# A change to a kernel

A Trainium2 kernel in Tile. Each change is traced through the code before it is run; then its result is given, and at the end why.

## The inputs

From the reference program:

~~~python
D_MODEL = 1024
BATCH = 1
SEQ = 512
DEPTH = 1
HEAD_DIM = 64
N_HEADS = 8
N_KV_HEADS = 2
GROUP = N_HEADS // N_KV_HEADS
WINDOW = 128
BLOCK = 128
ATTN_SCALE = HEAD_DIM ** -0.5
ATTN_WIDTH = N_HEADS * HEAD_DIM
KV_WIDTH = N_KV_HEADS * HEAD_DIM
CONV_GROUPS = 8
CONV_WIDTH = CONV_GROUPS * 64
CONV_K = 3
IN_WIDTH = ATTN_WIDTH + 2 * KV_WIDTH + 3 * CONV_WIDTH + 2 * D_MODEL
D_FF = 2816
FFN_CONV_K = 3
NORM_EPS = 1e-5
DEPTH_2 = 2
CHUNK = 64
MIX_WIDTH = D_MODEL
ATT_HEADS = 8
ATT_HEAD_DIM = 64
ATT_WIDTH = ATT_HEADS * ATT_HEAD_DIM
LEFT_CHUNKS = 8
BAND = (LEFT_CHUNKS + 1) * CHUNK
REL_CLIP = 256
RET_HEADS = 4
RET_HEAD_DIM = 128
RET_WIDTH = RET_HEADS * RET_HEAD_DIM
SPLIT_WIDTHS = (ATT_WIDTH, ATT_WIDTH, ATT_WIDTH, ATT_WIDTH,
                RET_WIDTH, RET_WIDTH, RET_WIDTH, RET_WIDTH)
IN_WIDTH_2 = sum(SPLIT_WIDTHS)
EPS = 1e-6
ROPE_BASE = 10000.0
NEG_INF = -1e30
_drawn_inputs = setup_inputs
def setup_inputs(seed=0):
    out = dict(first_inputs(seed))
    for name, value in second_inputs(seed + 1).items():
        if name != "x":
            out[name + "_2"] = value
    return out
def setup_inputs(seed=0):
    import zlib
    import numpy as np
    out = dict(_drawn_inputs(seed))
    spreads = {}
    factors = {'sinks': 7.599, 'ffn_norm': 2.922, 'rel_bias_2': 8.0, 'final_gain_2': 2.867}
    for name, (base, spread) in spreads.items():
        noise = np.random.default_rng([zlib.crc32(name.encode()), seed]).standard_normal(out[name].shape)
        drawn = base * np.exp(spread * noise) if base else spread * noise
        out[name] = __import__('jax').numpy.asarray(drawn.astype(out[name].dtype))
    for name, factor in factors.items():
        out[name] = (out[name] * factor).astype(out[name].dtype)
    return out
~~~

## The kernel

This version passes the check below. Parts that the changes do not touch are left out, as marked.

~~~python
from contextlib import ExitStack
import concourse.bass as bass
import concourse.tile as tile
from concourse import mybir
from concourse._compat import with_exitstack
from concourse.masks import make_identity
F32 = mybir.dt.float32
F32R = mybir.dt.float32r
I32 = mybir.dt.int32
AF = mybir.ActivationFunctionType
ALU = mybir.AluOpType
PSUM = bass.MemoryType.PSUM
P = 128
S = 512
NS = S // P
D = 1024
KD = D // P
HD = 64
GH = 4
# ... lines 20 to 22 left out
NEG = -1e30
EPS1 = 1e-5
EPS2 = 1e-6
LAYERS = 2
AH = 8
RH = 4
C_BIN = 0
C_G1 = C_BIN + 34
C_GF = C_G1 + KD
C_GL = C_GF + KD
# ... lines 33 to 35 left out
C_SINK = C_FW + 3 * 2 * NFF
C_FREQ = C_SINK + 8
# ... lines 38 to 59 left out
WID_K = (512, 384, 256, 128)
@with_exitstack
def block_kernel(ctx, tc, x, par, w_in, w_ab, w_cb, w_out, w_up, w_down, pos, w_in2, w_out2,
                 rel, fgain, mask, decay, out):
    nc = tc.nc
    V, A, T, G = nc.vector, nc.scalar, nc.tensor, nc.gpsimd
    cpool = ctx.enter_context(tc.tile_pool(name="cpool", bufs=1))
    wraw = ctx.enter_context(tc.tile_pool(name="wraw", bufs=3))
# ... lines 68 to 74 stand in the diff
    ps_sc = ctx.enter_context(tc.tile_pool(name="ps_sc", bufs=2, space=PSUM))
    ps_tp = ctx.enter_context(tc.tile_pool(name="ps_tp", bufs=1, space=PSUM))
    ps_pv = ctx.enter_context(tc.tile_pool(name="ps_pv", bufs=1, space=PSUM))
    def f32(ap):
        return ap.bitcast(F32)
    def hltile(name, dt=F32R, shape=(P, S)):
        return hl.tile(list(shape), dt, tag="hl", name=name)
    def wktile(name, shape=(P, S), dt=F32):
        return wk.tile(list(shape), dt, tag="wk", name=name)
    def mmtile():
        return ps_mm.tile([P, S], F32, tag="mm", name="mm")
    def sctile():
        return ps_sc.tile([P, S], F32, tag="sc", name="sc")
    def tptile():
        return ps_tp.tile([P, S], F32, tag="tp", name="tp")
    def pvtile():
        return ps_pv.tile([P, S], F32, tag="pv", name="pv")
    plan = []
    def plan_nk(w, k0, nk, n0, nn):
        plan.append((w, k0, nk, n0, nn))
    def plan_pair(w, n0, ks=((0, 4), (4, 8)), kbase=0, nn=256):
        for a, b in ks:
            plan_nk(w, kbase + a, b - a, n0, nn)
    PROJ1 = [("cc", 10), ("cx", 14), ("cb", 6), ("cc", 12), ("cx", 16), ("cb", 8)]
    GATES = [("ga", 18 + 2 * i) for i in range(4)] + [("gc", 26 + 2 * i) for i in range(4)]
    FF_K = {12: ((0, 4), (4, 8), (8, 12)), 10: ((0, 4), (4, 8), (8, 10))}
    for t in (0, 2, 4):
        plan_pair(w_in, t * P)
    for _, t in PROJ1:
        plan_pair(w_in, t * P)
    for _, t in GATES:
        plan_pair(w_in, t * P)
    for i in range(4):
        plan_pair(w_cb, i * 256, ((0, 4),))
    for i in range(4):
        plan_pair(w_ab, i * 256, ((0, 4),))
    for i in range(4):
        plan_pair(w_out, i * 256)
    for f0, f1 in HALVES:
        for j in range(f0, f1, 2):
            plan_pair(w_up, j * P)
            plan_pair(w_up, DFF + j * P)
        for i in range(4):
# ... lines 118 to 131 stand in the diff
            plan_nk(w, 0, 8, (20 + h) * P, P)
        for i in (28, 30):
            plan_pair(w, i * P)
        if l < LAYERS - 1:
            for i in range(4):
# ... lines 137 to 144 stand in the diff
    def load_to(n):
        while state["load"] < min(n, len(plan)):
            i = state["load"]
            w, k0, nk, n0, nn = plan[i]
            t = wraw.tile([P, nk, nn], F32, tag="raw", name="raw")
            nc.sync.dma_start(
                out=t, in_=w[k0 * P:(k0 + nk) * P, n0:n0 + nn].rearrange("(k p) n -> p k n", p=P)
            )
            raw_t[i] = t
            state["load"] += 1
    def split_to(n):
        while state["split"] < min(n, len(plan)):
            i = state["split"]
# ... lines 158 to 163 stand in the diff
            V.tensor_tensor(lo, t, f32(hi), op=ALU.subtract)
            split_t[i] = (hi, lo)
            state["split"] += 1
    def next_chunk(w, k0, n0):
        i = state["use"]
        assert plan[i][0] is w and plan[i][1] == k0 and plan[i][3] == n0, (i, plan[i][1:], k0, n0)
        split_to(i + 1 + SPLIT_AHEAD)
        load_to(i + 1 + LOAD_AHEAD)
        state["use"] += 1
        return split_t.pop(i)
    side = []
    def tick(n=1):
        for _ in range(n):
            while side:
                try:
                    next(side[0])
                    break
                except StopIteration:
                    side.pop(0)
    def drain_side():
        while side:
            tick()
    def mm3(ps, wt, n, kk, xs, first, last):
        hi, lo = wt
        for c, k in enumerate(kk):
            xh, xl = xs[k]
# ... lines 190 to 193 left out
    def proj_pair(w, n0, xs, evac, ks=((0, 4), (4, 8)), kbase=0):
        pss = [mmtile(), mmtile()]
        for c, (a, b) in enumerate(ks):
            wt = next_chunk(w, kbase + a, n0)
            for n in range(2):
                mm3(pss[n], wt, n, range(a, b), xs, c == 0, c == len(ks) - 1)
                if c == len(ks) - 1:
                    evac(n, pss[n])
                tick()
    def proj_one(w, n0, xs, evac):
        ps = mmtile()
        wt = next_chunk(w, 0, n0)
        hi, lo = wt
        for a in (0, 4):
            mm3(ps, (hi[:, a:a + 4], lo[:, a:a + 4]), 0, range(a, a + 4), xs, a == 0, a == 4)
# ... lines 209 to 211 left out
    def proj_tok(w, n0, xs, evac):
        pss = [mmtile() for _ in range(NS)]
        for k0 in range(0, KD, 2):
            hi, lo = next_chunk(w, k0, n0)
            for s in range(NS):
                ps = pss[s]
                for c in range(2):
                    k = k0 + c
                    xh, xl = xs[k]
                    a, b = xh[:, s * P:(s + 1) * P], xl[:, s * P:(s + 1) * P]
                    T.matmul(ps, lhsT=a, rhs=hi[:, c, :], start=k == 0, stop=False)
                    T.matmul(ps, lhsT=a, rhs=lo[:, c, :], start=False, stop=False)
                    T.matmul(ps, lhsT=b, rhs=hi[:, c, :], start=False, stop=k == KD - 1)
                if k0 == KD - 2:
# ... lines 226 to 247 stand in the diff
    G.memset(ones, 1.0)
    nsink = cpool.tile([P, 8], F32, name="nsink")
    mask_s = cpool.tile([P, 256], F32, name="mask_s")
    nc.scalar.dma_start(out=mask_s, in_=mask)
    def col(c, n=1):
        return par_s[:, c:c + n]
    def sum_squares(ssq, k, h, scale=1.0):
        if k == 0:
            A.activation(ssq, h, AF.Square, scale=scale)
        else:
# ... lines 258 to 305 stand in the diff
        xl = hltile("xl")
        A.activation(xh, xps[k], AF.Copy, scale=col(C_G1 + k))
# ... lines 308 to 316 stand in the diff
    KH, KL = {}, {}
    def dup_split(u, b, rows, names):
# ... lines 319 to 326 stand in the diff
            V.tensor_tensor(u, ps, R, op=ALU.mult)
            for e in range(2):
                r0, r1 = (0, 64) if e == 0 else (64, 0)
                q = hltile("qs")
                A.activation(q[r0:r0 + 64], u[r0:r0 + 64], AF.Identity, bias=b[r0:r0 + 64])
                V.scalar_tensor_tensor(q[r1:r1 + 64], u[r0:r0 + 64], b[r0:r0 + 64], f32(q[r0:r0 + 64]),
                                       op0=ALU.add, op1=ALU.subtract)
                QS[2 * t + e] = q
        return go
    def stack_k(u, b, key):
        for e in range(2):
            r0, r1 = (0, 64) if e == 0 else (64, 0)
            kh = hltile("kh")
            kl = hltile("kl")
            for r in (r0, r1):
                if b is None:
                    A.activation(kh[r:r + 64], u[r0:r0 + 64], AF.Copy)
                else:
                    A.activation(kh[r:r + 64], u[r0:r0 + 64], AF.Identity, bias=b[r0:r0 + 64])
# ... lines 346 to 353 left out
    def evac_kv1(n, ps):
        b = col(C_BIN + 4 + n)
        u = wktile("u")
        V.tensor_tensor(u, ps, R, op=ALU.mult)
# ... lines 358 to 361 left out
        A.activation(vt, u, AF.Identity, bias=b)
        tp = tptile()
        for s in range(NS):
            T.transpose(tp[:, s * P:(s + 1) * P], vt[:, s * P:(s + 1) * P], ident)
        for s in range(NS):
            src = tp[:, s * P:(s + 1) * P].rearrange("p (g d) -> p g d", d=HD)
# ... lines 368 to 371 left out
    def attention1():
        for g in range(2):
            for a in (2 * g, 2 * g + 1):
                attF[a] = hltile("attF", dt=F32)
            for n in range(NS):
                k0 = max(n - 1, 0)
                nk = n - k0 + 1
# ... lines 379 to 399 left out
                sums = sm.tile([P, GH], F32, tag="sums", name="sums")
                A.activation(es, es, AF.Exp)
                for j in range(GH):
                    A.activation(st[:, j, 0:w], st[:, j, 0:w], AF.Exp, bias=ngm[:, j:j + 1],
                                 accum_out=sums[:, j:j + 1])
# ... lines 405 to 411 left out
                for kk in range(nk):
                    tp = tptile()
# ... lines 414 to 441 left out
        A.activation(dst, u, AF.Copy, scale=col(base + 2 * stride + c))
# ... lines 443 to 446 left out
    def evac_conv(kind, t0):
        def go(n, ps):
            t = t0 + n
            b = col(C_BIN + t)
            u = hltile("cu", dt=F32)
            V.tensor_tensor(u, ps, R, op=ALU.mult)
            if kind == "cc":
                ccu[t - 10] = u
            elif kind == "cx":
                i = t - 14
                A.activation(u, u, AF.Identity, bias=b)
                c = ccu.pop(i)
                V.scalar_tensor_tensor(c, c, col(C_BIN + 10 + i), u, op0=ALU.add, op1=ALU.mult)
                taps(u, c, i, C_CW, 4)
                cvt[i] = u
            else:
                i = t - 6
                y = cvt.pop(i)
                V.scalar_tensor_tensor(y, u, b, y, op0=ALU.add, op1=ALU.mult)
                conv[i] = split_act(y, "cv")
        return go
    gate = {}
    def evac_gate(t0):
        def go(n, ps):
# ... lines 471 to 477 stand in the diff
        proj_pair(w_in, p * P, xn, evac_q1(p))
    proj_pair(w_in, 4 * P, xn, evac_kv1)
    side.append(attention1())
    for kind, t in PROJ1:
        proj_pair(w_in, t * P, xn, evac_conv(kind, t))
    drain_side()
    for kind, t in GATES:
        proj_pair(w_in, t * P, xn, evac_gate(t))
    merged = [None] * KD
# ... lines 487 to 501 stand in the diff
    for i in range(4):
        proj_pair(w_ab, i * 256, att1, evac_abranch(2 * i), ks=((0, 4),))
    def residual(gains, xs, also=None):
        def mk(t0):
            def go(n, ps):
# ... lines 507 to 534 stand in the diff
            taps(y, u, j + (NFF if is_val else 0), C_FW, 2 * NFF)
            if not is_val:
                A.activation(y, y, AF.Silu)
                gact[j] = y
            else:
                ga = gact.pop(j)
                V.tensor_tensor(ga, ga, y, op=ALU.mult)
                gff[j] = split_act(ga, "gf")
        return go
    hn2 = [None] * KD
    ev2 = residual(gl2, hn2, C_GL)
    ev1 = residual(None, None)
    for f0, f1 in HALVES:
# ... lines 548 to 617 stand in the diff
                src = ps[:, g * 256:(g + 1) * 256].rearrange("p (h d) -> p h d", d=HD)
                A.activation(t[:, :, 0, :], src, AF.Copy, scale=Rc[:, s:s + 1])
                V.scalar_tensor_tensor(t[:, :, 1, :], src, Rc[:, s:s + 1], f32(t[:, :, 0, :]),
                                       op0=ALU.mult, op1=ALU.subtract)
                VV[s, g] = t
# ... lines 623 to 634 stand in the diff
            def go(ps):
                u = wktile("u")
                V.tensor_tensor(u, ps, R, op=ALU.mult)
                stack_k(u, None, 2 * p)
# ... lines 639 to 645 stand in the diff
                T.matmul(o, lhsT=q[:, i * P:(i + 1) * P], rhs=kh[:, 0:WID_Q[i]], start=True, stop=False)
                T.matmul(o, lhsT=q[:, i * P:(i + 1) * P], rhs=kl[:, 0:WID_Q[i]], start=False, stop=True)
            def bias_max(o, i):
                V.tensor_tensor_reduce(
                    out=st[:, OFF_Q[i]:OFF_Q[i] + WID_Q[i]], in0=o, in1=tb[:, S - WID_Q[i]:S], scale=1.0,
                    scalar=-3e38, op0=ALU.add, op1=ALU.max, accum_out=mx[:, i:i + 1],
                )
            b0, b1 = sctile(), sctile()
            score(b0[:, 0:128], 0)
            score(b0[:, 128:512], 2)
            score(b1, 3)
            bias_max(b0[:, 0:128], 0)
            bias_max(b0[:, 128:512], 2)
            bias_max(b1, 3)
            yield
# ... lines 661 to 668 stand in the diff
            for i in range(NS):
                sl = st[:, OFF_Q[i]:OFF_Q[i] + WID_Q[i]]
                A.activation(sl, sl, AF.Exp, bias=ngm[:, i:i + 1], accum_out=sums[:, i:i + 1])
            rs = sm.tile([P, NS], F32, tag="rs", name="rs")
            V.reciprocal(rs, sums)
            for i in range(NS):
                sl = st[:, OFF_Q[i]:OFF_Q[i] + WID_Q[i]]
                V.tensor_scalar(sl, sl, rs[:, i:i + 1], None, op0=ALU.mult)
            yield
            yield
            pth = a5.tile([P, 1280], F32R, tag="a5", name="pth")
            ptl = a5.tile([P, 1280], F32R, tag="a5", name="ptl")
            def tr(o, j):
                for i in range(j, NS):
                    T.transpose(o[:, (i - j) * P:(i - j + 1) * P],
                                st[:, OFF_Q[i] + j * P:OFF_Q[i] + (j + 1) * P], ident)
            def ev(o, a, b):
                A.activation(pth[:, a:b], o, AF.Copy)
                V.tensor_tensor(ptl[:, a:b], o, f32(pth[:, a:b]), op=ALU.subtract)
            t0, t1 = tptile(), tptile()
# ... lines 689 to 693 left out
            yield
            t2 = tptile()
            tr(t2[:, 0:256], 2)
            ev(t2[:, 0:256], 1024, 1280)
            yield
            pv = pvtile()
            for j in range(NS):
                vv = VV[j, h // 4][:, h % 4, :, :].rearrange("p a d -> p (a d)")
                for n, src in enumerate((pth, ptl)):
                    T.matmul(pv[:, j * P:S], lhsT=vv, rhs=src[:, OFF_K[j]:OFF_K[j] + WID_K[j]],
                             start=j == 0 and n == 0, stop=j == NS - 1 and n == 1)
            r = 64 * (h % 2)
            tmp = wktile("ptmp")
# ... lines 707 to 718 stand in the diff
        def evac_rv(s, ps):
            h = hltile("rvh")
            lo = hltile("rvl")
            A.activation(h, ps, AF.Copy, scale=Rc[:, s:s + 1])
            V.scalar_tensor_tensor(lo, ps, Rc[:, s:s + 1], f32(h), op0=ALU.mult, op1=ALU.subtract)
            RV[s] = (h, lo)
        def evac_rot(dst, h):
            def go(ps):
                sw = wktile("sw")
                A.activation(sw[0:64], ps[64:128], AF.Copy)
                A.activation(sw[64:128], ps[0:64], AF.Copy)
                u = wktile("u")
                V.tensor_tensor(u, ps, CR, op=ALU.mult)
                V.tensor_tensor(sw, sw, SR, op=ALU.mult)
# ... lines 733 to 746 stand in the diff
            def score(o, j):
                for n, (a, b) in enumerate(((kh, qh), (kh, ql), (kl, qh))):
                    T.matmul(o, lhsT=a[:, j * P:(j + 1) * P], rhs=b[:, j * P:S], start=n == 0, stop=n == 2)
            def ev(o, j):
                sl = slice(OFF_K[j], OFF_K[j] + WID_K[j])
                V.tensor_tensor(au[:, sl], o, dec[:, 0:WID_K[j]], op=ALU.mult)
                A.activation(ah[:, sl], au[:, sl], AF.Copy)
                V.tensor_tensor(al[:, sl], au[:, sl], f32(ah[:, sl]), op=ALU.subtract)
            b0, b1 = sctile(), sctile()
            score(b0, 0)
            ev(b0, 0)
            score(b1[:, 0:384], 1)
            score(b1[:, 384:512], 3)
            ev(b1[:, 0:384], 1)
            ev(b1[:, 384:512], 3)
            yield
# ... lines 763 to 768 stand in the diff
            for j in range(NS):
                vh, vl = RV[j][0][:, h * P:(h + 1) * P], RV[j][1][:, h * P:(h + 1) * P]
                sl = slice(OFF_K[j], OFF_K[j] + WID_K[j])
                for n, (a, b) in enumerate(((vh, ah), (vh, al), (vl, ah))):
# ... lines 773 to 862 stand in the diff
    j = np.arange(2 * P)[None, :]
    dist = q + P - j
    mask = np.where((dist >= 0) & (dist < P), 0.0, NEG).astype(np.float32)
    p = np.arange(P)[:, None]
    t = np.arange(S)[None, :]
    lg = np.log1p(-np.exp2(-5.0 - np.arange(RH)))[:, None, None]
    dec = np.exp(np.abs(t - p)[None] * lg) * P ** -0.5
    dec = np.where((t < 64) & (p >= 64), 0.0, dec).astype(np.float32)
    freq = np.tile(np.array(ROT_FREQ, np.float32), 2)[:, None]
    return mask, dec, freq
def kernel(**inputs):
# ... lines 874 to 877 left out
    mask, dec, freq = _constants()
    def cols(v):
        return v.reshape(-1, P).T
# ... lines 881 to 919 left out
~~~

## The check

Each version is built for the chip and then run in the instruction-level simulator with its race detector on. The run must end, and the outputs must be finite and agree with the reference within bounds. A version can fail by a data race, a semaphore race, a deadlock, NaN or inf, wrong values, a read of memory that it has not written, or a refusal by the build. The simulator fills memory that was never written with NaN and refuses most reads of bytes that still belong to an earlier tile. Tile gives a tile its slot at its first write; tiles of one tag take their slots in the order in which the code first writes them, while other ready work may be reordered; a deadlock over slots is found when the kernel is built.

## Change 1, to the kernel above

~~~diff
--- before.py
+++ after.py
@@ -68,7 +68,7 @@
     wsp = ctx.enter_context(tc.tile_pool(name="wsp", bufs=3))
     hpool = ctx.enter_context(tc.tile_pool(name="hpool", bufs=1))
     hl = ctx.enter_context(tc.tile_pool(name="hl", bufs=48))
-    wk = ctx.enter_context(tc.tile_pool(name="wk", bufs=5))
+    wk = ctx.enter_context(tc.tile_pool(name="wk", bufs=6))
     a5 = ctx.enter_context(tc.tile_pool(name="a5", bufs=4))
     sm = ctx.enter_context(tc.tile_pool(name="sm", bufs=6))
     ps_mm = ctx.enter_context(tc.tile_pool(name="ps_mm", bufs=4, space=PSUM))
@@ -118,14 +118,14 @@
             plan_pair(w_down, i * 256, FF_K[f1 - f0], kbase=f0)
     for l in range(LAYERS):
         w = w_in2[l]
-        for i in (12, 14):
-            plan_pair(w, i * P)
-        for k0 in range(0, 8, 2):
+        for k0 in range(0, KD, 2):
             plan_nk(w, k0, 2, 8 * P, 512)
         for p in range(4):
             plan_nk(w, 0, 8, p * P, P)
             plan_nk(w, 0, 8, (4 + p) * P, P)
-        for k0 in range(0, 8, 2):
+            if p % 2:
+                plan_pair(w, (11 + p) * P)
+        for k0 in range(0, KD, 2):
             plan_nk(w, k0, 2, 24 * P, 512)
         for h in range(RH):
             plan_nk(w, 0, 8, (16 + h) * P, P)
@@ -137,8 +137,9 @@
                 plan_pair(w_out2[l], i * 256)
         else:
             for c in range(2):
-                for k0 in range(0, 8, 2):
+                for k0 in range(0, KD, 2):
                     plan_nk(w_out2[l], k0, 2, c * 512, 512)
+    resident = set(range(len(plan) - 4, len(plan)))
     raw_t, split_t = {}, {}
     state = dict(load=0, split=0, use=0)
     LOAD_AHEAD, SPLIT_AHEAD = 5, 2
@@ -158,6 +159,16 @@
             load_to(i + 1)
             _, _, nk, _, nn = plan[i]
             t = raw_t.pop(i)
+            if i in resident:
+                hi, lo = [], []
+                for k in range(nk):
+                    hi.append(hltile("wrh"))
+                    lo.append(hltile("wrl"))
+                    A.activation(hi[k], t[:, k, :], AF.Copy)
+                    V.tensor_tensor(lo[k], t[:, k, :], f32(hi[k]), op=ALU.subtract)
+                split_t[i] = (hi, lo)
+                state["split"] += 1
+                continue
             hi = wsp.tile([P, nk, nn], F32R, tag="whi", name="whi")
             lo = wsp.tile([P, nk, nn], F32R, tag="wlo", name="wlo")
             A.activation(hi, t, AF.Copy)
@@ -226,22 +237,23 @@
                     evac(s, ps)
                 if s % 2:
                     tick()
-    def split_act(src, name):
+    def split_act(src, name, scale=1.0):
         h = hltile(name + "h")
         lo = hltile(name + "l")
-        A.activation(h, src, AF.Copy)
-        V.tensor_tensor(lo, src, f32(h), op=ALU.subtract)
+        A.activation(h, src, AF.Copy, scale=scale)
+        if scale == 1.0:
+            V.tensor_tensor(lo, src, f32(h), op=ALU.subtract)
+        else:
+            V.scalar_tensor_tensor(lo, src, scale, f32(h), op0=ALU.mult, op1=ALU.subtract)
         return h, lo
     xt = []
     for s in range(NS):
         t = a5.tile([P, D], F32, tag="a5", name="xt")
         (nc.sync if s % 2 == 0 else nc.scalar).dma_start(out=t, in_=x[s * P:(s + 1) * P, :])
         xt.append(t)
-        if s == 1:
-            load_to(1)
-    load_to(2)
     par_s = cpool.tile([P, NPAR], F32, name="par_s")
     nc.scalar.dma_start(out=par_s, in_=par)
+    load_to(2)
     ident = cpool.tile([P, P], F32, name="ident")
     make_identity(nc, ident)
     ones = cpool.tile([P, P], F32, name="ones")
@@ -258,48 +270,42 @@
             sq = wktile("sq")
             A.activation(sq, h, AF.Square, scale=scale)
             G.tensor_tensor(ssq, ssq, sq, op=ALU.add)
-    def rsqrt_of(v, y, t):
-        A.activation(y, v, AF.Ln)
-        A.activation(y, y, AF.Exp, scale=-0.5)
-        V.tensor_tensor(t, y, y, op=ALU.mult)
-        V.scalar_tensor_tensor(t, t, -0.5, v, op0=ALU.mult, op1=ALU.mult)
-        V.scalar_tensor_tensor(y, t, 1.5, y, op0=ALU.add, op1=ALU.mult)
-    def use_exp_set():
-        A.preload_act_table_set("natural_log_exp_and_others")
-    def norm_bcast(ssq, n, eps, dst, pre=None):
-        ps = pvtile()
-        T.matmul(ps, lhsT=ones, rhs=ssq, start=True, stop=True)
-        v = wktile("nv")
-        t = wktile("nt")
-        mean_eps(v, ps, n, eps, pre)
-        rsqrt_of(v, dst, t)
-    def norm_cols(ssq, n, eps, dst, pre=None):
-        ps = tptile()
-        for s in range(NS):
-            T.matmul(ps[:, s:s + 1], lhsT=ssq[:, s * P:(s + 1) * P], rhs=ones[:, 0:1], start=True, stop=True)
-        v = sm.tile([P, NS], F32, tag="ncv", name="ncv")
-        t = sm.tile([P, NS], F32, tag="nct", name="nct")
-        mean_eps(v, ps[:, 0:NS], n, eps, pre)
-        rsqrt_of(v, dst, t)
-    def mean_eps(v, ps, n, eps, pre):
+    def rsqrt_rows(v, y):
+        t = sm.tile(list(v.shape), F32, tag="nt", name="nt")
+        V.tensor_scalar(y.bitcast(I32), v.bitcast(I32), -0.5, 1597463007.0, op0=ALU.mult, op1=ALU.add)
+        for _ in range(3):
+            V.tensor_tensor(t, y, y, op=ALU.mult)
+            V.scalar_tensor_tensor(t, t, -0.5, v, op0=ALU.mult, op1=ALU.mult)
+            V.scalar_tensor_tensor(y, t, 1.5, y, op0=ALU.add, op1=ALU.mult)
+    def norm_rows(total, n, eps, dst, pre=None):
+        v = sm.tile([P, NS], F32, tag="nv", name="nv")
         if pre is None:
-            V.tensor_scalar(v, ps, 1.0 / n, eps, op0=ALU.mult, op1=ALU.add)
+            V.tensor_scalar(v, total, 1.0 / n, eps, op0=ALU.mult, op1=ALU.add)
         else:
-            V.scalar_tensor_tensor(v, ps, 1.0 / n, pre, op0=ALU.mult, op1=ALU.mult)
+            V.scalar_tensor_tensor(v, total, 1.0 / n, pre, op0=ALU.mult, op1=ALU.mult)
             V.tensor_tensor(v, v, pre, op=ALU.mult)
             V.tensor_scalar(v, v, eps, None, op0=ALU.add)
+        rsqrt_rows(v, dst)
+    def token_sums(o, sq):
+        for s in range(NS):
+            T.matmul(o[:, s:s + 1], lhsT=sq[:, s * P:(s + 1) * P], rhs=ones[:, 0:1], start=True, stop=True)
+    def spread(o, rows):
+        for s in range(NS):
+            T.transpose(o[:, s * P:(s + 1) * P], rows[:, s:s + 1].to_broadcast([P, P]), ident)
     R = cpool.tile([P, S], F32, name="R")
-    Rq = cpool.tile([P, S], F32, name="Rq")
     Rc = cpool.tile([P, NS], F32, name="Rc")
-    ssq = cpool.tile([P, S], F32, name="ssq")
-    ssq2 = cpool.tile([P, S], F32, name="ssq2")
+    hb = cpool.tile([P, 2 * KD], F32, name="hb")
     gl2 = cpool.tile([P, KD], F32, name="gl2")
     hT = [hpool.tile([P, S], F32, tag=f"hT{k}", name=f"hT{k}") for k in range(KD)]
-    use_exp_set()
     xps = [mmtile(), mmtile(), mmtile(), sctile(), sctile(), tptile(), pvtile(), mmtile()]
     for s in range(NS):
         for k in range(KD):
             T.transpose(xps[k][:, s * P:(s + 1) * P], xt[s][:, k * P:(k + 1) * P], ident)
+    junk = wraw.tile([P, D], F32, tag="raw", name="junk")
+    tot = sm.tile([P, NS], F32, tag="tot", name="tot")
+    for s in range(NS):
+        A.activation(junk, xt[s], AF.Square, accum_out=tot[:, s:s + 1])
+    norm_rows(tot, D, EPS1, Rc)
     xn = []
     for k in range(KD):
         xh = hltile("xh")
@@ -308,9 +314,12 @@
         V.scalar_tensor_tensor(xl, xps[k], col(C_G1 + k), f32(xh), op0=ALU.mult, op1=ALU.subtract)
         V.tensor_copy(hT[k], xps[k])
         xn.append((xh, xl))
-    split_to(1)
-    for k in range(KD):
-        sum_squares(ssq, k, hT[k])
+        if k == 1:
+            split_to(1)
+    rps = sctile()
+    spread(rps, Rc)
+    V.tensor_copy(R, rps)
+    V.tensor_scalar(hb, col(C_BIN + 18, 2 * KD), 0.5, None, op0=ALU.mult)
     V.tensor_tensor(gl2, col(C_GL, KD), col(C_G2, KD), op=ALU.mult)
     V.tensor_scalar(nsink, col(C_SINK, 8), -1.0, None, op0=ALU.mult)
     QS = {}
@@ -319,8 +328,6 @@
         pass
     def evac_q1(p):
         def go(n, ps):
-            if p == 0 and n == 0:
-                norm_bcast(ssq, D, EPS1, R)
             t = p + n
             b = col(C_BIN + t)
             u = wktile("u")
@@ -471,7 +478,7 @@
             t = t0 + n
             u = hltile("gate", dt=F32)
             V.tensor_tensor(u, ps, R, op=ALU.mult)
-            A.activation(u, u, AF.Sigmoid, bias=col(C_BIN + t))
+            A.activation(u, u, AF.Tanh, scale=0.5, bias=hb[:, t - 18:t - 17])
             gate[t - 18] = u
         return go
     for p in (0, 2):
@@ -487,15 +494,15 @@
     def evac_cbranch(t0):
         def go(n, ps):
             g = gate[8 + t0 + n]
-            V.tensor_tensor(g, ps, g, op=ALU.mult)
+            V.scalar_tensor_tensor(g, g, 1.0, ps, op0=ALU.add, op1=ALU.mult)
         return go
     def evac_abranch(t0):
         def go(n, ps):
             t = t0 + n
             ga, gc = gate.pop(t), gate.pop(8 + t)
-            V.tensor_tensor(ga, ps, ga, op=ALU.mult)
+            V.scalar_tensor_tensor(ga, ga, 1.0, ps, op0=ALU.add, op1=ALU.mult)
             V.tensor_tensor(ga, ga, gc, op=ALU.add)
-            merged[t] = split_act(ga, "mg")
+            merged[t] = split_act(ga, "mg", 0.5)
         return go
     for i in range(4):
         proj_pair(w_cb, i * 256, conv, evac_cbranch(2 * i), ks=((0, 4),))
@@ -507,28 +514,56 @@
                 t = t0 + n
                 V.tensor_tensor(hT[t], ps, hT[t], op=ALU.add)
                 if gains is not None:
+                    if t == 0:
+                        sums["ssq"] = hltile("ssq", dt=F32)
+                        sums["ssq2"] = hltile("ssq2", dt=F32) if also is not None else None
                     xh = hltile("xh")
                     xl = hltile("xl")
                     A.activation(xh, hT[t], AF.Copy, scale=gains[:, t:t + 1])
                     V.scalar_tensor_tensor(xl, hT[t], gains[:, t:t + 1], f32(xh), op0=ALU.mult, op1=ALU.subtract)
                     xs[t] = (xh, xl)
-                    sum_squares(ssq, t, hT[t])
+                    sum_squares(sums["ssq"], t, hT[t])
                     if also is not None:
-                        sum_squares(ssq2, t, hT[t], col(also + t))
+                        sum_squares(sums["ssq2"], t, hT[t], col(also + t))
             return go
         return mk
+    sums = {}
     hn = [None] * KD
-    use_exp_set()
     ev = residual(col(C_GF, KD), hn)
     for i in range(4):
         proj_pair(w_out, i * 256, merged, ev(2 * i))
+    cosT = cpool.tile([P, S], F32, name="cosT")
+    sinT = cpool.tile([P, S], F32, name="sinT")
+    halfpi = cpool.tile([P, 1], F32, name="halfpi")
+    V.memset(halfpi, 1.5707963267948966)
+    def rotation_tables():
+        posi = wktile("posi", dt=I32)
+        nc.scalar.dma_start(out=posi, in_=pos.to_broadcast([P, S]))
+        ang = wktile("ang")
+        V.tensor_copy(ang, posi)
+        V.tensor_scalar(ang, ang, col(C_FREQ), None, op0=ALU.mult)
+        turns = wktile("turns")
+        V.tensor_scalar(turns, ang, 0.15915494309189535, 12582912.0, op0=ALU.mult, op1=ALU.add)
+        V.tensor_scalar(turns, turns, 12582912.0, None, op0=ALU.subtract)
+        for c in (6.28125, 0.0019350051879882812, 3.0199159819567e-07):
+            V.scalar_tensor_tensor(ang, turns, -c, ang, op0=ALU.mult, op1=ALU.add)
+        V.tensor_scalar(ang, ang, 3.1415925, -3.1415925, op0=ALU.min, op1=ALU.max)
+        A.activation(cosT, ang, AF.Abs)
+        A.activation(cosT, cosT, AF.Sin, scale=-1.0, bias=halfpi)
+        A.activation(sinT[0:64], ang[0:64], AF.Sin, scale=-1.0)
+        A.activation(sinT[64:128], ang[64:128], AF.Sin)
     gff = {}
     gact = {}
     def evac_up(j0, is_val):
         def go(n, ps):
             j = j0 + n
             if j == 0 and not is_val:
-                norm_bcast(ssq, D, EPS1, R)
+                ps2 = pvtile()
+                token_sums(ps2, sums["ssq"])
+                norm_rows(ps2[:, 0:NS], D, EPS1, Rc)
+                rps = tptile()
+                spread(rps, Rc)
+                V.tensor_copy(R, rps)
             u = wktile("u")
             y = wktile("y") if is_val else hltile("ga", dt=F32)
             V.tensor_tensor(u, ps, R, op=ALU.mult)
@@ -548,70 +583,72 @@
         for j in range(f0, f1, 2):
             proj_pair(w_up, j * P, hn, evac_up(j, False))
             proj_pair(w_up, DFF + j * P, hn, evac_up(j, True))
+            if j == 14:
+                rotation_tables()
         last = f1 == NFF
         xs = [gff.pop(f0 + k) for k in range(f1 - f0)]
         for i in range(4):
             proj_pair(w_down, i * 256, xs, (ev2 if last else ev1)(2 * i), ks=FF_K[f1 - f0], kbase=f0)
-    posi = wktile("posi", dt=I32)
-    nc.scalar.dma_start(out=posi, in_=pos.to_broadcast([P, S]))
-    ang = wktile("ang")
-    V.tensor_copy(ang, posi)
-    V.tensor_scalar(ang, ang, col(C_FREQ), None, op0=ALU.mult)
-    turns = wktile("turns")
-    V.tensor_scalar(turns, ang, 0.15915494309189535, 12582912.0, op0=ALU.mult, op1=ALU.add)
-    V.tensor_scalar(turns, turns, 12582912.0, None, op0=ALU.subtract)
-    for c in (6.28125, 0.0019350051879882812, 3.0199159819567e-07):
-        V.scalar_tensor_tensor(ang, turns, -c, ang, op0=ALU.mult, op1=ALU.add)
-    V.tensor_scalar(ang, ang, 3.1415925, -3.1415925, op0=ALU.min, op1=ALU.max)
-    cosT = cpool.tile([P, S], F32, name="cosT")
-    sinT = cpool.tile([P, S], F32, name="sinT")
-    halfpi = cpool.tile([P, 1], F32, name="halfpi")
-    V.memset(halfpi, 1.5707963267948966)
-    A.activation(cosT, ang, AF.Abs)
-    A.activation(cosT, cosT, AF.Sin, scale=-1.0, bias=halfpi)
-    A.activation(sinT[0:64], ang[0:64], AF.Sin, scale=-1.0)
-    A.activation(sinT[64:128], ang[64:128], AF.Sin)
     CR = cpool.tile([P, S], F32, name="CR")
     SR = cpool.tile([P, S], F32, name="SR")
     hcur = hn2
     for l in range(LAYERS):
         w = w_in2[l]
         strips = {}
-        def strip(h, l=l, strips=strips):
-            t = wk.tile([P, S], F32, tag="strip", name="strip", bufs=2)
-            nc.scalar.dma_start(out=t, in_=rel[l, h])
-            G.memset(t[0:64, S - 64:S], NEG)
-            strips[h] = t
-        ysil = {}
+        queue = [rel[l, h] for h in range(AH)] + [decay[h] for h in range(RH)]
+        def strip(queue=queue, strips=strips):
+            n = len(strips)
+            if n == len(queue):
+                return
+            t = wk.tile([P, S], F32, tag="strip", name="strip", bufs=3)
+            nc.scalar.dma_start(out=t, in_=queue[n])
+            if n < AH:
+                G.memset(t[0:64, S - 64:S], NEG)
+            strips[n] = t
+        ysil, gated = {}, {}
         y2 = [None] * KD
         VV = {}
         QS.clear(); KH.clear(); KL.clear()
-        use_exp_set()
-        def evac_silu(base, first):
+        def evac_silu(base):
             def go(n, ps):
-                if first and n == 0:
-                    if l == 0:
-                        norm_bcast(ssq, D, EPS1, R)
-                        norm_cols(ssq, D, EPS1, Rc)
-                        for t in range(KD):
-                            V.scalar_tensor_tensor(hT[t], hT[t], col(C_GL + t), R, op0=ALU.mult, op1=ALU.mult)
-                        rx = wktile("rx")
-                        norm_bcast(ssq2, D, EPS2, rx, pre=R)
-                        V.tensor_tensor(R, R, rx, op=ALU.mult)
-                        rxc = sm.tile([P, NS], F32, tag="rxc", name="rxc")
-                        norm_cols(ssq2, D, EPS2, rxc, pre=Rc)
-                        V.tensor_tensor(Rc, Rc, rxc, op=ALU.mult)
-                    else:
-                        norm_bcast(ssq, D, EPS2, R)
-                        norm_cols(ssq, D, EPS2, Rc)
-                    V.tensor_scalar(Rq, R, HD ** -0.5, None, op0=ALU.mult)
-                    V.tensor_tensor(CR, cosT, R, op=ALU.mult)
-                    V.tensor_tensor(SR, sinT, R, op=ALU.mult)
                 u = hltile("sil", dt=F32)
+                th = wktile("th")
                 V.tensor_tensor(u, ps, R, op=ALU.mult)
-                A.activation(u, u, AF.Silu)
+                A.activation(th, u, AF.Tanh, scale=0.5)
+                V.scalar_tensor_tensor(u, th, 1.0, u, op0=ALU.add, op1=ALU.mult)
                 ysil[base + n] = u
+                gate_out(base + n)
             return go
+        def gate_out(i):
+            if i in gated and i in ysil:
+                y, sil = gated.pop(i), ysil.pop(i)
+                V.tensor_tensor(y, y, sil, op=ALU.mult)
+                y2[i] = split_act(y, "y", 0.5)
+        def layer_norm():
+            r1 = None
+            o = tptile()
+            token_sums(o, sums["ssq"])
+            if l == 0:
+                token_sums(o[:, NS:2 * NS], sums["ssq2"])
+                r1 = sm.tile([P, NS], F32, tag="r1", name="r1")
+                norm_rows(o[:, 0:NS], D, EPS1, r1)
+                norm_rows(o[:, NS:2 * NS], D, EPS2, Rc, pre=r1)
+                V.tensor_tensor(Rc, Rc, r1, op=ALU.mult)
+            else:
+                norm_rows(o[:, 0:NS], D, EPS2, Rc)
+            o = pvtile()
+            spread(o, Rc)
+            A.activation(R, o, AF.Copy)
+            return r1
+        def end_of_first_block(r1):
+            o = tptile()
+            spread(o, r1)
+            rb = hltile("rb", dt=F32)
+            V.tensor_copy(rb, o)
+            yield
+            for t in range(KD):
+                V.scalar_tensor_tensor(hT[t], hT[t], col(C_GL + t), rb, op0=ALU.mult, op1=ALU.mult)
+                yield
         def evac_v(s, ps):
             for g in range(2):
                 t = hltile("vv2", shape=(P, AH // 2, 2, HD))
@@ -623,12 +660,13 @@
         def evac_q2(p):
             def go(ps):
                 u = wktile("u")
-                V.tensor_tensor(u, ps, Rq, op=ALU.mult)
+                V.tensor_tensor(u, ps, R, op=ALU.mult)
                 for e in range(2):
                     r0, r1 = (0, 64) if e == 0 else (64, 0)
                     q = hltile("qs")
-                    A.activation(q[r0:r0 + 64], u[r0:r0 + 64], AF.Copy)
-                    V.tensor_tensor(q[r1:r1 + 64], u[r0:r0 + 64], f32(q[r0:r0 + 64]), op=ALU.subtract)
+                    A.activation(q[r0:r0 + 64], u[r0:r0 + 64], AF.Copy, scale=HD ** -0.5)
+                    V.scalar_tensor_tensor(q[r1:r1 + 64], u[r0:r0 + 64], HD ** -0.5, f32(q[r0:r0 + 64]),
+                                           op0=ALU.mult, op1=ALU.subtract)
                     QS[2 * p + e] = q
             return go
         def evac_k2(p):
@@ -639,7 +677,7 @@
             return go
         def head_att(h, yu):
             q, kh, kl = QS.pop(h), KH.pop(h), KL.pop(h)
-            tb = strips.pop(h)
+            tb = strips[h]
             st = a5.tile([P, 1280], F32, tag="a5", name="st")
             mx = sm.tile([P, NS], F32, tag="mx", name="mx")
             def score(o, i):
@@ -661,8 +699,7 @@
             b2 = sctile()
             score(b2[:, 0:256], 1)
             bias_max(b2[:, 0:256], 1)
-            if h + 2 < AH:
-                strip(h + 2)
+            strip()
             ngm = sm.tile([P, NS], F32, tag="ngm", name="ngm")
             V.tensor_scalar(ngm, mx, -1.0, None, op0=ALU.mult)
             sums = sm.tile([P, NS], F32, tag="sums", name="sums")
@@ -707,12 +744,11 @@
             A.activation(tmp[r:r + 64], pv[64:128], AF.Copy)
             V.tensor_tensor(yu[r:r + 64], pv[0:64], tmp[r:r + 64], op=ALU.add)
             if h % 2:
-                sil = ysil.pop(h // 2)
-                V.tensor_tensor(sil, yu, sil, op=ALU.mult)
-                y2[h // 2] = split_act(sil, "y")
+                gated[h // 2] = yu
+                gate_out(h // 2)
             yield
         def pair_att(p):
-            yu = wk.tile([P, S], F32, tag="yu", name="yu", bufs=2)
+            yu = hltile("yu", dt=F32)
             for h in (2 * p, 2 * p + 1):
                 yield from head_att(h, yu)
         RQ, RK, RV = {}, {}, {}
@@ -733,14 +769,9 @@
                 V.tensor_tensor(u, u, sw, op=ALU.add)
                 dst[h] = split_act(u, "rot")
             return go
-        oret, decs = {}, {}
-        def dstrip(h):
-            t = wk.tile([P, S], F32, tag="strip", name="dstrip", bufs=2)
-            nc.scalar.dma_start(out=t, in_=decay[h])
-            decs[h] = t
         def head_ret(h):
             (qh, ql), (kh, kl) = RQ.pop(h), RK.pop(h)
-            dec = decs.pop(h)
+            dec = strips[AH + h]
             ah = a5.tile([P, 1280], F32R, tag="a5", name="ah")
             al = a5.tile([P, 1280], F32R, tag="a5", name="al")
             au = a5.tile([P, 1280], F32, tag="a5", name="au")
@@ -763,6 +794,7 @@
             b2 = sctile()
             score(b2[:, 0:256], 2)
             ev(b2[:, 0:256], 2)
+            strip()
             yield
             yield
             pv = pvtile()
@@ -773,90 +805,98 @@
                     T.matmul(pv[:, j * P:S], lhsT=a, rhs=b[:, sl], start=j == 0 and n == 0,
                              stop=j == NS - 1 and n == 2)
             sq = wktile("sq")
-            if h + 2 < RH:
-                dstrip(h + 2)
             o = hltile("oret", dt=F32)
             A.activation(sq, pv, AF.Square)
             V.tensor_copy(o, pv)
             yield
-            rr = wktile("rr")
-            norm_bcast(sq, P, EPS2, rr)
-            V.tensor_tensor(o, o, rr, op=ALU.mult)
-            oret[h] = o
-            yield
-        def ret_out(h):
-            sil = ysil.pop(4 + h)
-            o = oret.pop(h)
-            V.tensor_tensor(o, o, sil, op=ALU.mult)
-            y2[4 + h] = split_act(o, "y")
-        for i in range(2):
-            proj_pair(w, (12 + 2 * i) * P, hcur, evac_silu(2 * i, i == 0))
-            if i == 0:
-                strip(0)
-                strip(1)
-        use_exp_set()
+            rt = tptile()
+            token_sums(rt, sq)
+            rr = sm.tile([P, NS], F32, tag="rr", name="rr")
+            norm_rows(rt[:, 0:NS], P, EPS2, rr)
+            yield
+            rt = tptile()
+            spread(rt, rr)
+            V.tensor_tensor(o, o, rt, op=ALU.mult)
+            gated[4 + h] = o
+            gate_out(4 + h)
+            yield
+        for _ in range(3):
+            strip()
+        r1 = layer_norm()
         proj_tok(w, 8 * P, hcur, evac_v)
+        if r1 is not None:
+            side.append(end_of_first_block(r1))
         for p in range(4):
             proj_one(w, p * P, hcur, evac_q2(p))
             proj_one(w, (4 + p) * P, hcur, evac_k2(p))
             side.append(pair_att(p))
+            if p % 2:
+                proj_pair(w, (11 + p) * P, hcur, evac_silu(p - 1))
         proj_tok(w, 24 * P, hcur, evac_rv)
-        drain_side()
-        dstrip(0)
-        dstrip(1)
         for h in range(RH):
             proj_one(w, (16 + h) * P, hcur, evac_rot(RQ, h))
             proj_one(w, (20 + h) * P, hcur, evac_rot(RK, h))
+            if h == 0:
+                V.tensor_tensor(CR, cosT, R, op=ALU.mult)
+                V.tensor_tensor(SR, sinT, R, op=ALU.mult)
             side.append(head_ret(h))
-        if l == LAYERS - 1:
-            htok = [hltile("htok", dt=F32) for _ in range(2 * NS)]
-            def to_tokens():
-                for s in range(NS):
-                    for c in range(2):
-                        tp = tptile()
-                        for k in range(4):
-                            T.transpose(tp[:, k * P:(k + 1) * P], hT[4 * c + k][:, s * P:(s + 1) * P], ident)
-                        A.activation(htok[2 * s + c], tp, AF.Copy)
-                        yield
-            side.append(to_tokens())
         for i in range(2):
-            proj_pair(w, (28 + 2 * i) * P, hcur, evac_silu(4 + 2 * i, False))
+            proj_pair(w, (28 + 2 * i) * P, hcur, evac_silu(4 + 2 * i))
         drain_side()
-        for h in range(RH):
-            ret_out(h)
         if l < LAYERS - 1:
-            use_exp_set()
             hnext = [None] * KD
             ev = residual(col(C_G2 + KD * (l + 1), KD), hnext)
             for i in range(4):
                 proj_pair(w_out2[l], i * 256, y2, ev(2 * i))
             hcur = hnext
+    w = w_out2[LAYERS - 1]
     fg = a5.tile([P, D], F32, tag="a5", name="fg")
     nc.scalar.dma_start(out=fg, in_=fgain.to_broadcast([P, D]))
-    use_exp_set()
     fss = sm.tile([P, 2, NS], F32, tag="fss", name="fss", bufs=1)
-    def evac_final(c):
-        def go(s, ps):
-            t = htok[2 * s + c]
-            V.tensor_tensor(t, ps, t, op=ALU.add)
-            sq = wktile("sq")
-            A.activation(sq, t, AF.Square, accum_out=fss[:, c, s:s + 1])
-            if c == 0:
-                return
-            v = sm.tile([P, 1], F32, tag="fv", name="fv")
-            r = sm.tile([P, 1], F32, tag="fr", name="fr")
-            q = sm.tile([P, 1], F32, tag="fq", name="fq")
-            V.tensor_tensor(v, fss[:, 0, s:s + 1], fss[:, 1, s:s + 1], op=ALU.add)
-            V.tensor_scalar(v, v, 1.0 / D, EPS2, op0=ALU.mult, op1=ALU.add)
-            rsqrt_of(v, r, q)
-            for e in range(2):
-                th = htok[2 * s + e]
-                V.scalar_tensor_tensor(th, th, r, fg[:, e * 512:(e + 1) * 512], op0=ALU.mult, op1=ALU.mult)
-                (nc.sync if e else nc.scalar).dma_start(
-                    out=out[s * P:(s + 1) * P, e * 512:(e + 1) * 512], in_=th)
-        return go
-    for c in range(2):
-        proj_tok(w_out2[LAYERS - 1], c * 512, y2, evac_final(c))
+    def mm_tok(ps, s, k, hi, lo):
+        xh, xl = y2[k]
+        a, b = xh[:, s * P:(s + 1) * P], xl[:, s * P:(s + 1) * P]
+        T.matmul(ps, lhsT=a, rhs=hi, start=k == 0, stop=False)
+        T.matmul(ps, lhsT=a, rhs=lo, start=False, stop=False)
+        T.matmul(ps, lhsT=b, rhs=hi, start=False, stop=k == KD - 1)
+    def add_residual(ps, c, s):
+        for k in range(4):
+            T.matmul(ps[:, k * P:(k + 1) * P], lhsT=hT[4 * c + k][:, s * P:(s + 1) * P], rhs=ident,
+                     start=False, stop=False)
+    pss = [mmtile() for _ in range(NS)]
+    outs = []
+    for k0 in range(0, KD, 2):
+        hi, lo = next_chunk(w, k0, 0)
+        for s in range(NS):
+            for c in range(2):
+                mm_tok(pss[s], s, k0 + c, hi[:, c, :], lo[:, c, :])
+            if k0 == 2:
+                add_residual(pss[s], 0, s)
+            if k0 == KD - 2:
+                sq = wktile("sq")
+                A.activation(sq, pss[s], AF.Square, accum_out=fss[:, 0, s:s + 1])
+                t = hltile("t", dt=F32)
+                V.tensor_tensor(t, pss[s], fg[:, 0:512], op=ALU.mult)
+                outs.append(t)
+    wts = [next_chunk(w, k0, 512) for k0 in range(0, KD, 2)]
+    for s in range(NS):
+        ps = sctile() if s % 2 else mmtile()
+        for k in range(KD):
+            mm_tok(ps, s, k, wts[k // 2][0][k % 2], wts[k // 2][1][k % 2])
+            if k == 3:
+                add_residual(ps, 1, s)
+        sq = wktile("sq")
+        A.activation(sq, ps, AF.Square, accum_out=fss[:, 1, s:s + 1])
+        v = sm.tile([P, 1], F32, tag="fv", name="fv")
+        rr = sm.tile([P, 1], F32, tag="fr", name="fr")
+        V.tensor_tensor(v, fss[:, 0, s:s + 1], fss[:, 1, s:s + 1], op=ALU.add)
+        V.tensor_scalar(v, v, 1.0 / D, EPS2, op0=ALU.mult, op1=ALU.add)
+        rsqrt_rows(v, rr)
+        t, t2 = outs[s], hltile("t", dt=F32)
+        V.scalar_tensor_tensor(t2, ps, rr, fg[:, 512:1024], op0=ALU.mult, op1=ALU.mult)
+        A.activation(t, t, AF.Copy, scale=rr)
+        nc.sync.dma_start(out=out[s * P:(s + 1) * P, 512:1024], in_=t2)
+        nc.scalar.dma_start(out=out[s * P:(s + 1) * P, 0:512], in_=t)
 def _constants():
     import numpy as np
     q = np.arange(P)[:, None]
~~~

### Trace

1. The hunks in order.
- `wk` bufs go 5 to 6.
- The plan for each second-block layer is reordered, so the silu pairs 12 and 14 follow p = 1 and p = 3. The last four chunks become `resident` in `hl` tiles.
- `split_act` takes a scale, and the first loads move.
- `rsqrt_of`, `norm_bcast` and `norm_cols` give way to `rsqrt_rows`, `norm_rows`, `token_sums` and `spread`. `Rq`, `ssq` and `ssq2` leave `cpool`; `hb` and `junk` appear.
- The first norm comes from `xt`, and the gates use Tanh.
- The sums of squares become `hl` tiles, and `rotation_tables` moves to j == 14.
- The second block gets a `strip` queue (bufs=3), `gated`/`gate_out`, `layer_norm`, `end_of_first_block`, `yu` in `hl`, and new places for the `CR` and `SR` writes.
- The final projection adds the residual on TensorE.

2. Plan against use. For p = 0..3 the plan gives p, 4+p, and for odd p the pair 11+p, that is 12 and 14. The calls are `proj_one(w, p * P...)`, `proj_one(w, (4 + p) * P...)`, then `proj_pair(w, (11 + p) * P...)`. Silu bases p-1 are 0 and 2. The assert in `next_chunk` holds, and the final chunks at n0 = 0 then 512 match too.

3. Space. The `wk` tag grows by one tile of 2 KiB and `strip` by one of 2 KiB; `yu` gives back two of 2 KiB. `cpool` loses three 2 KiB tiles and gains 64 bytes for `hb`. The new `sm` tags are a few columns each. No sum is needed.

4. `junk` takes a third `raw` slot beside chunks 0 and 1. Its 1024 floats are 4 KiB, the same as [P,4,256]. `split_to(1)` releases raw 0 before chunk 2 is loaded, so no cycle forms here.

5. `rsqrt_rows`: the integer bits of v are multiplied by -0.5 and 1597463007 is added. The Trainium skill's VectorE page says that integers are converted to fp32, so the sum is rounded to about 2^7. Beside a 2^23 mantissa that is a good seed, and three Newton steps finish it. The first write goes through a bitcast of `y`, and it precedes every read of it.

6. First norm: `tot[:, s]` holds one token per partition, so `Rc` is per token. `spread` transposes a broadcast column, giving out[j, t] = Rc[t] in every partition. `rps` reuses an `sc` bank after its `xps` tile has been read.

7. Gates: sigmoid(x) = 0.5(1 + tanh(x/2)). `hb[:, t - 18:t - 17]` covers t = 18..33, which is 16 columns. Both branches form (g+1)*ps, and `split_act(ga, "mg", 0.5)` supplies the half. Silu works likewise through `gate_out`.

8. `sums["ssq"]` is made at t == 0 and written there by Square. `evac_up` at j == 0 reads it, and later `layer_norm` reads it. `sums["ssq2"]` exists for `ev2` only and is read only for l == 0. In `layer_norm` the groups share a bank at columns 0..7, each a single matmul with start. The Trainium skill's PSUM page says that such a start clears bits, not data, so the earlier columns survive.

9. Strips: three are loaded at the start, and head h asks for strip h+3 after its last `bias_max`. Head 0 fetches 3, head 7 fetches 10, and ret 0 fetches 11; after that `n == len(queue)` returns. Each slot is reused after its last reader.

10. Do the rotation factors exist when first used? `cosT` and `sinT` are written in `rotation_tables()` at j == 14, ahead of the second block. `CR = cpool.tile(...)` and `SR = cpool.tile(...)` only declare tiles. The removed `evac_silu` lines were `V.tensor_tensor(CR, cosT, R, op=ALU.mult)` and its `SR` twin, run at the first evacuation of a layer. The new writes stand here:
`proj_one(w, (16 + h) * P, hcur, evac_rot(RQ, h))`
`proj_one(w, (20 + h) * P, hcur, evac_rot(RK, h))`
`if h == 0: V.tensor_tensor(CR, cosT, R, op=ALU.mult)`.

11. First trip, l = 0, h = 0. `proj_one` receives `evac_rot(RQ, 0)`. Its last lines are left out, but its PSUM tile is local and the callback is handed to nothing else printed, so the evacuation belongs to that call. The callback contains `V.tensor_tensor(u, ps, CR, op=ALU.mult)` and `V.tensor_tensor(sw, sw, SR, op=ALU.mult)`. No printed line has written either tile by then. The K evacuation for h = 0 reads them too, and only afterwards come the two writes. Dependency tracking follows code order: with no earlier writer, the reads have nothing to wait for, and the later writes are ordered behind them.

12. Middle and last trips: for l = 0, h = 1..3, `CR` and `SR` hold layer 0's values. For l = 1, h = 0, the reads would get layer 0's products while `R` already belongs to layer 1. h = 1..3 are right again. So the first meeting is at l = 0, h = 0, where the bytes were never written; the layer 1 error lies behind it.

13. Could the side queue delay the reads past the writes? `side.append(head_ret(h))` holds only the retention heads. The evacuations run in `proj_one`, not in `side`. That escape is closed.

14. `end_of_first_block` is queued at l = 0 and rewrites `hT`. The residual at the end of the layer reads `hT` after `drain_side()`, so it is complete.

15. `hl` occupancy with the former mid-layer drain gone depends on the ticks of `proj_one`, whose lines are left out. No deadlock follows from printed lines.

16. Final block: chunks are split two ahead, so the 16 resident tiles arrive beside `y2`'s 16 and four `outs`, well under 48. `add_residual` uses start=False after k = 3 over columns already written in the same group, so it adds.

17. Weighing: the arithmetic rewrites and the strip queue hold. The certain fault on every schedule is the read of `CR` and `SR` in the first rotary evacuation before any write. Since the tiles are unwritten, this should surface as a read of unwritten memory rather than as NaN in an output or wrong values; the stale layer 1 factors come later and would not be reached.

Verdict before the run: it reads memory that it has not written, or goes out of bounds (chance of passing: 3 in 100).

### Result

The version read memory that it had not written, or went out of bounds.

~~~text
RuntimeError: Attempt to read data for sbuf tensor CR_5193 (id: 777) accessed memory that's uninitialized
~~~

## Trying a fix

Steps 10 to 12 already found this fault. The message names sbuf tensor `CR_5193`, id 777, as uninitialized: it is the tile `CR`, read by `evac_rot` at l = 0, h = 0. A repair must supply both products after `layer_norm` writes `R` and before the first rotary projection; one pair ahead of the loop serves both layers.

~~~diff
--- before.py
+++ after.py
@@ -834,10 +834,9 @@
                 proj_pair(w, (11 + p) * P, hcur, evac_silu(p - 1))
         proj_tok(w, 24 * P, hcur, evac_rv)
+        V.tensor_tensor(CR, cosT, R, op=ALU.mult)
+        V.tensor_tensor(SR, sinT, R, op=ALU.mult)
         for h in range(RH):
             proj_one(w, (16 + h) * P, hcur, evac_rot(RQ, h))
             proj_one(w, (20 + h) * P, hcur, evac_rot(RK, h))
-            if h == 0:
-                V.tensor_tensor(CR, cosT, R, op=ALU.mult)
-                V.tensor_tensor(SR, sinT, R, op=ALU.mult)
             side.append(head_ret(h))
         for i in range(2):
~~~

The pair now follows `layer_norm` and precedes every `evac_rot` of its layer, so each read has a writer and layer 1 gets its own factors instead of layer 0's. No tile, slot or byte is added, and the writes wait only for earlier uses. The build already reached the simulator, so an `hl` deadlock is unlikely. The remaining risk is a later numerical fault that the stopped run never reached. Chance of passing: 92 in 100.

The patched version passed the check.

The run confirms that both products are now written before the rotary evacuations that read them; it was not made on a chip. The patch cures the fault and gives up no part of the change. In the forecast, "the writes wait only for earlier uses" is false: they also wait for the writes of `cosT`, `sinT` and `R`. Just before `proj_tok(w, 24 * P, hcur, evac_rv)` would serve as well. The claim that a repair must come before the first rotary projection is too strict: the matmuls do not read `CR` or `SR`, so writes placed in the first `evac_rot` callback of a layer, ahead of its reads, would also do.

## Why change 1 failed

A tile should be written, in code order, before it is read: a reader with no earlier writer has nothing to wait for, and the message shows such a read refused here. Before the change the writes stood in a layer's first `evac_silu`, which ran ahead of every rotary evacuation.

The code shows that a chip would be harmed: head 0 of layer 0 would be rotated by whatever bytes lie there, and head 0 of layer 1 by stale factors.

The trace in hindsight. The verdict was right. Step 11 decided it. It rested partly on the left-out end of `proj_one`, which the message bears out. Step 13 is false as an account of the queue: "holds only the retention heads". `side` also receives `pair_att(p)` and `end_of_first_block(r1)`, and the `drain_side()` ahead of retention is gone; none of these reads `CR`, so the conclusion stands. Step 15 left `hl` occupancy open on unseen lines; a deadlock over slots is found when the kernel is built, and both the failed and the patched version were built, which settles it. The stale factors at layer 1, head 0 in step 12 are absent from the patched version.

To carry over. When a change moves the computation of a derived table out of a callback, find the first callback that reads the table and check that the new write precedes that read in code order, on the first trip and again on the trip where the source value changes.
